# A change to a kernel

A Trainium2 kernel in Tile. Each change is traced through the code before it is run; then its result is given, and at the end why.

## The inputs

From the reference program:

~~~python
D_MODEL = 2048
BATCH = 1
SEQ = 256
DEPTH = 2
N_MIXERS = 4
EPS = 1e-6
CHUNK = 64
RET_HEADS = 8
RET_DK = D_MODEL // RET_HEADS
RET_DV = 2 * RET_DK
RET_IN = 2 * RET_HEADS * RET_DK + 2 * RET_HEADS * RET_DV
ROPE_BASE = 10000.0
CONV_WIDTH = 3
GLA_HEADS = 4
GLA_DK = D_MODEL // 2 // GLA_HEADS
GLA_DV = D_MODEL // GLA_HEADS
GLA_GATE_RANK = 16
GLA_GATE_TAU = 16.0
GLA_IN = 2 * GLA_HEADS * GLA_DK + 2 * GLA_HEADS * GLA_DV + GLA_GATE_RANK
POOL_WINDOWS = (2, 4, 8, 16)
POOL_GROUPS = len(POOL_WINDOWS)
POOL_GROUP = D_MODEL // POOL_GROUPS
D_FF = -(-8 * D_MODEL // (3 * 256)) * 256
N_RET = (DEPTH + 3) // N_MIXERS
N_CONV = (DEPTH + 2) // N_MIXERS
N_GLA = (DEPTH + 1) // N_MIXERS
N_POOL = DEPTH // N_MIXERS
kernel_name = "interleaved_hybrid_ret_conv_gla_pool_adaln"
_drawn_inputs = setup_inputs
def setup_inputs(seed: int = 0) -> dict:
    key = jax.random.key(seed)
    ks = jax.random.split(key, 20)
    D = D_MODEL
    return {
        "x": _normal(ks[0], (BATCH, SEQ, D), 1.0),
        "c": _normal(ks[1], (BATCH, D), 1.0),
        "positions": jnp.broadcast_to(jnp.arange(SEQ, dtype=jnp.int32), (BATCH, SEQ)),
        "w_mod": _normal(ks[2], (DEPTH, D, 6 * D), 0.5 * D ** -0.5),
        "b_mod": _normal(ks[3], (DEPTH, 6 * D), 0.02),
        "norm1_g": 1.0 + _normal(ks[4], (DEPTH, D), 0.02),
        "norm2_g": 1.0 + _normal(ks[5], (DEPTH, D), 0.02),
        "ret_w_in": _normal(ks[6], (N_RET, D, RET_IN), D ** -0.5),
        "ret_w_out": _normal(ks[7], (N_RET, RET_HEADS * RET_DV, D), (RET_HEADS * RET_DV) ** -0.5),
        "conv_w_in": _normal(ks[8], (N_CONV, D, 3 * D), D ** -0.5),
        "conv_w": _normal(ks[9], (N_CONV, CONV_WIDTH, D), CONV_WIDTH ** -0.5),
        "conv_w_out": _normal(ks[10], (N_CONV, D, D), D ** -0.5),
        "gla_w_in": _normal(ks[11], (N_GLA, D, GLA_IN), D ** -0.5),
        "gla_w_gate_up": _normal(ks[12], (N_GLA, GLA_GATE_RANK, GLA_HEADS * GLA_DK), GLA_GATE_RANK ** -0.5),
        "gla_b_gate": _normal(ks[13], (N_GLA, GLA_HEADS * GLA_DK), 0.02),
        "gla_w_out": _normal(ks[14], (N_GLA, GLA_HEADS * GLA_DV, D), (GLA_HEADS * GLA_DV) ** -0.5),
        "pool_w": _normal(ks[15], (N_POOL, POOL_GROUPS, POOL_GROUP, POOL_GROUP), POOL_GROUP ** -0.5),
        "pool_scale": 1.0 + _normal(ks[16], (N_POOL, D), 0.1),
        "ffn_w_in": _normal(ks[17], (DEPTH, D, 2 * D_FF), D ** -0.5),
        "ffn_w_out": _normal(ks[18], (DEPTH, D_FF, D), D_FF ** -0.5),
        "final_g": 1.0 + _normal(ks[19], (D,), 0.02),
    }
def setup_inputs(seed=0):
    import zlib
    import numpy as np
    out = dict(_drawn_inputs(seed))
    spreads = {}
    factors = {'norm1_g': 3.43, 'norm2_g': 6.381, 'final_g': 2.92}
    for name, (base, spread) in spreads.items():
        noise = np.random.default_rng([zlib.crc32(name.encode()), seed]).standard_normal(out[name].shape)
        drawn = base * np.exp(spread * noise) if base else spread * noise
        out[name] = __import__('jax').numpy.asarray(drawn.astype(out[name].dtype))
    for name, factor in factors.items():
        out[name] = (out[name] * factor).astype(out[name].dtype)
    return out
~~~

## The kernel

This version passes the check below. Parts that the changes do not touch are left out, as marked.

~~~python
import math
from contextlib import ExitStack
import numpy as np
import concourse.bass as bass
import concourse.tile as tile
from concourse import mybir
from concourse._compat import with_exitstack
F32 = mybir.dt.float32
F32R = mybir.dt.float32r
I32 = mybir.dt.int32
AF = mybir.ActivationFunctionType
ALU = mybir.AluOpType
PSUM = bass.MemoryType.PSUM
P = 128
D = 2048
S = 256
KT = D // P
DEPTH = 2
EPS = 1e-6
HEADS = 8
DK = 256
DV = 512
DFF = 5632
FT = DFF // P
CONV_W = 3
ROPE_BASE = 10000.0
CHUNK = 2048
HALF = 1024
SPANS = (((0, 1), (0, 2)), ((2, 3), (0, 6)), ((0, 1), (2, 10)), ((2, 3), (6, 12)), ((4,), (0, 16)))
HEAD_ORDER = (4, 0, 2, 1, 5, 3, 6, 7)
ROW_STEPS = (1.4, 2.0)
START_RAWS = 4
LEAD = 6
ROOTS_AT, SPREAD_AT = 1, 3
TAIL_ROWS = 6
IN_SEVEN, OUT_SEVEN, TURNS_AT, BESIDE_CB, BESIDE_SUMS = (3, 5), (2, 4, 6), 2, 40, 48
LAST_TILES = 20, 24
STORE_AT, LOAD_AT = 0, 2
LEAD_RET, LEAD_CONV, LEAD_FFN = 6, 4, 2
AHEAD = 2
MOD_LEAD = 64
MOST = 0.045
MOD_PRIO = -300
STEPS = (8, 8, 20)
RAW_BUFS = 3
PART_BUFS = 4
LEFT, ENDS, EARLIER = 8, 2, 120
Q0, K0, V0, G0 = 0, HEADS * DK, 2 * HEADS * DK, 2 * HEADS * DK + HEADS * DV
SH1, SC1, GT1, SH2, SC2, GT2 = range(6)
class Group:
    def __init__(self, cols, width=P, ks=range(KT)):
        self.items = [c if isinstance(c, tuple) else (c, width) for c in cols]
        self.cols, self.ks = [c for c, _ in self.items], list(ks)
        self.n = sum(w for _, w in self.items) // P
    def blocks(self):
        return [(k, c, w) for k in self.ks for c, w in self.items]
    def uses(self):
        return [(self, k, c, w) for k in self.ks for c, w in self.items]
def ret_in_groups():
    qkg, v = [], []
    for h in range(HEADS):
        q = [Q0 + h * DK + i * P for i in range(2)]
        k = [K0 + h * DK + i * P for i in range(2)]
        qkg.append([q, k, [(G0 + h * DV, DV)]])
        v.append(Group([V0 + h * DV], DV))
    done = [0] * HEADS
    spans = []
    for heads, (a, b) in SPANS:
        assert all(done[h] == a for h in heads)
        for h in heads:
            done[h] = b
        spans.append(Group([c for h in heads for part in qkg[h] for c in part], ks=range(a, b)))
    rest = [[Group(c, ks=range(done[h], KT)) for c in qkg[h]] for h in range(HEADS)]
    return spans, list(zip(rest, v))
def led(cols):
    return [Group(cols[:LEAD])] + [Group([c]) for c in cols[LEAD:]]
def out_groups(parts, tail, lead):
    cols = [c * P for c in range(KT)]
    out = []
    for ks in parts:
        led = cols[:lead]
        out.append([Group(led, ks=ks[:-tail])] + [Group([c], ks=ks[-tail:]) for c in led])
        out[-1] += [Group([c], ks=ks) for c in cols[lead:]]
    return out
def halves(rows):
    n = rows // P // 2
    return [range(n), range(n, 2 * n)]
def head_rows():
    n = DV // P
    ks = [n * h + i for h in HEAD_ORDER for i in range(n)]
    return [ks[: len(ks) // 2], ks[len(ks) // 2 :]]
def conv_in_groups():
    return led([part * D + j * P for j in range(KT) for part in range(3)])
def ffn_in_groups():
    n = FT // 2
    cols = [[part * DFF + j * P for j in range(s * n, (s + 1) * n) for part in range(2)] for s in range(2)]
    return [led(cols[0]), [Group([c]) for c in cols[1]]]
RET_SPANS, RET_HEADS = ret_in_groups()
FIRST_KS = SPANS[0][1][1]
RET_OUT = out_groups(head_rows(), DV // P, LEAD_RET)
CONV_IN = conv_in_groups()
CONV_OUT = out_groups([range(KT)], 1, LEAD_CONV)[0]
FFN_IN = ffn_in_groups()
FFN_OUT = out_groups(halves(DFF), 2, LEAD_FFN)
class Seven:
    n = 2 * DV // P
    def __init__(self, cols, ks):
        self.cols, self.ks = cols, list(ks)
    def blocks(self):
        (a, b), (i, j) = self.cols, self.ks
        return [(i, a, DV), (i, b, DV), (j, b, DV), (j, a, DV)]
    def uses(self):
        return [(self, None, n, DV) for n in ("B22", "B21", "T1", "T3", "B11", "T2", "T4")]
def in_pairs(cols, rows, sevens):
    return [Seven(cols, r) if i in sevens else Group(cols, DV, ks=r) for i, r in rows]
def last_in():
    n, rows = LAST_TILES[0], [(i, [2 * i, 2 * i + 1]) for i in range(KT // 2)]
    cols = [part * DFF + j * P for j in range(n - 4, n) for part in range(2)]
    firsts = [Group(cols[:LEAD])] + [Group([c]) for c in cols[LEAD:]]
    fours = [[*range(0, n - 4, 4)], [*range(n, FT, 4)]]
    return firsts, [[in_pairs([j * P, DFF + j * P], rows, IN_SEVEN) for j in js] for js in fours]
def last_out(part):
    first, n = part * LAST_TILES[0], LAST_TILES[part]
    order = list(range(n // 2))
    if not part:
        a, b = order[-2:]
        order = order[:5] + [a, order[6], b, order[5], order[7]]
    rows = [(i, [first + 2 * i, first + 2 * i + 1]) for i in order]
    out = []
    for c in range(0, D, 2 * DV):
        cols, rest = [c, c + DV], 0
        if part and c + 2 * DV == D:
            rest = TAIL_ROWS // 2
        out.append(in_pairs(cols, rows[: len(rows) - rest], OUT_SEVEN))
        if rest:
            out[-1] += [Group([col], DV, ks=[k for _, r in rows[-rest:] for k in r]) for col in cols]
    return out
LAST_FIRSTS, LAST_IN = last_in()
LAST_OUT = [last_out(part) for part in range(2)]
def in_use_order():
    for g in RET_SPANS:
        yield "ret_w_in", 0, g
    for n, h in enumerate(HEAD_ORDER):
# ... lines 144 to 149 left out
    for layer in range(DEPTH):
# ... lines 151 to 155 left out
        for part in range(2):
            ins, outs = FFN_IN[part], FFN_OUT[part]
            if layer == DEPTH - 1:
                ins, outs = sum(LAST_IN[part], [] if part else LAST_FIRSTS), sum(LAST_OUT[part], [])
            for g in ins:
                yield "ffn_w_in", layer, g
            for g in outs:
                yield "ffn_w_out", layer, g
def laid_out(arrays):
    total = sum(g.n * P * len(g.ks) for _, _, g in in_use_order())
    out = np.empty((total // CHUNK, P, CHUNK), np.float32)
    at = 0
    for key, i, g in in_use_order():
        assert not isinstance(g, Seven) or at % CHUNK == 0
        for k, c, w in g.blocks():
            o = at % CHUNK
            out[at // CHUNK, :, o : o + w] = arrays[key][i, k * P : (k + 1) * P, c : c + w]
            at += w
    assert at == total and total % CHUNK == 0
    return out
def columns(v):
    return np.ascontiguousarray(v.reshape(-1, P).T)
def table():
    inv = ROPE_BASE ** -np.linspace(0.0, 1.0, DK // 2)
    gamma = 1.0 - 2.0 ** (-5.0 - np.arange(HEADS))
    lag = np.arange(S)[None, :] - np.arange(P)[:, None]
    decay = np.where(lag >= 0, gamma[:, None, None] ** np.maximum(lag, 0), 0.0) * DK**-0.5
    parts = [inv[:, None], np.eye(P), decay.transpose(1, 0, 2).reshape(P, HEADS * S)]
    return np.ascontiguousarray(np.concatenate(parts, axis=1).astype(np.float32))
@with_exitstack
def trunk(ctx: ExitStack, tc: tile.TileContext, x_in, c_in, pos_in, w_mod, cols_in, gain_in, tab_in, w_all, out):
    nc = tc.nc
    const = ctx.enter_context(tc.tile_pool(name="const", bufs=1))
    work = ctx.enter_context(tc.tile_pool(name="work", bufs=2))
    wpool = ctx.enter_context(tc.tile_pool(name="wpool", bufs=PART_BUFS))
    ps = ctx.enter_context(tc.tile_pool(name="ps", bufs=8, space=PSUM))
    serial = [0]
    def name(s):
        serial[0] += 1
        return f"{s}_{serial[0]}"
    def tmp(tag, shape=(P, S), dtype=F32, pool=work, bufs=None):
        return pool.tile(list(shape), dtype, tag=tag, name=name(tag), bufs=bufs)
    ctx.enter_context(tc.manual_schedule(engines={mybir.EngineType.PE}))
    ones = const.tile([P, P], F32, tag="ones", name="ones")
    nc.vector.memset(ones, 1.0)
    cb = const.tile([P, D], F32, tag="cb", name="cb")
    const.tile([P, BESIDE_CB], F32, tag="beside_cb", name="beside_cb")
    x4 = [const.tile([P, 4, S], F32, tag=f"x{i}", name=f"x{i}") for i in range(0, KT, 4)]
    x = [t[:, j, :] for t in x4 for j in range(4)]
    n_cols = cols_in.shape[1]
    cols = const.tile([P, n_cols], F32, tag="cols", name="cols")
    at = [0]
    def taken(n):
        at[0] += n
        return cols[:, at[0] - n : at[0]]
# ... lines 211 to 214 left out
    tab = const.tile([P, 1 + P], F32, tag="tab", name="tab")
    inv_freq, ident = tab[:, 0:1], tab[:, 1 : 1 + P]
    half = const.tile([P, 2], F32, tag="half", name="half")
# ... lines 218 to 220 left out
    mod_a = [[const.tile([P, KT], F32, tag=f"a{l}{i}", name=f"a{l}{i}") for i in range(2)] for l in range(DEPTH)]
    mod_s = [[const.tile([P, KT], F32, tag=f"s{l}{i}", name=f"s{l}{i}") for i in range(2)] for l in range(DEPTH)]
    mod_g = [[const.tile([P, KT], F32, tag=f"g{l}{i}", name=f"g{l}{i}") for i in range(2)] for l in range(DEPTH)]
    def mod_raw(t, pool=wpool, bufs=RAW_BUFS):
        raw = pool.tile([P, CHUNK], F32, tag="raw", name=name("raw"), bufs=bufs)
        nc.sync.dma_start(raw, w_mod[t])
        return raw
    def modulation(layer, which, j):
        t = layer * 6 * KT + which * KT + j
        raw = mod_raw(t)
# ... lines 231 to 235 left out
        if which in (SC1, SC2):
            m = tmp("mcol", (P, 1), bufs=4)
            nc.gpsimd.tensor_scalar(m, total, b, 1.0, op0=ALU.add, op1=ALU.add)
            dst = mod_a[layer][norm][:, j : j + 1]
            nc.gpsimd.tensor_tensor(dst, m, gain[norm][layer][:, j : j + 1], op=ALU.mult)
        else:
            dst = (mod_s if which in (SH1, SH2) else mod_g)[layer][norm][:, j : j + 1]
            nc.gpsimd.tensor_tensor(dst, total, b, op=ALU.add)
    todo = []
    for layer in range(DEPTH):
        order = [GT1, SC2, SH2, GT2] if layer == 0 else [SC1, SH1, GT1, SC2, SH2, GT2]
        todo += [(layer, which, j) for which in order for j in range(KT)]
    n_mod = len(todo)
    todo.reverse()
    first = RET_SPANS[0].n * FIRST_KS
    early = sum(g.n * len(g.ks) for g in RET_SPANS)
    plan_mod = [(early, 0), (1024, 18), (1984, 49), (5184, n_mod)]
    units, allowed = [0], [0.0]
    def paced(n):
        units[0] += n
        due = 0
        for (a, i), (b, j) in zip(plan_mod, plan_mod[1:]):
            if units[0] >= a:
                due = min(j, i + (units[0] - a) * (j - i) // (b - a))
        allowed[0] = min(allowed[0] + n * MOST, 2.0) if n <= 64 else 0.0
        while todo and n_mod - len(todo) < due and allowed[0] >= 1.0:
            allowed[0] -= 1.0
            modulation(*todo.pop())
    def needed(layer, which, last=KT - 1):
        while any(m[:2] == (layer, which) and m[2] <= last for m in todo):
            modulation(*todo.pop())
    groups = [g for _, _, g in in_use_order()]
    order = [use for g in groups for use in g.uses()]
    order.reverse()
    ready, place, raws, fetched, n_fetched = [], [None], [], [], [0]
    in_seven, n = set(), 0
    for g in groups:
        if isinstance(g, Seven):
            in_seven.add(n // CHUNK)
        n += g.n * P * len(g.ks)
    pieces = [(i, p) for i in range(w_all.shape[0]) for p in ((2, 3, 4, 5) if i in in_seven else (0, 1))]
    def fetch():
        raw = wpool.tile([P, CHUNK], F32, tag="raw", name=name("raw"), bufs=RAW_BUFS)
        nc.sync.dma_start(raw, w_all[n_fetched[0]])
        n_fetched[0] += 1
        fetched.append(raw)
    def prepare(between=None):
        if prepared[0] == len(pieces):
            return
        block, piece = pieces[prepared[0]]
        prepared[0] += 1
        if piece in (0, 2):
            if not fetched:
                fetch()
            raws[:] = [fetched.pop(0)]
            while first <= units[0] < early and len(fetched) < RAW_BUFS - 1 and n_fetched[0] < w_all.shape[0]:
                fetch()
        whole = raws[0]
        b = [whole[:, i : i + DV] for i in range(0, CHUNK, DV)]
        raw = whole[:, :HALF] if piece in (0, 4) else whole[:, HALF:]
        if piece == 2:
            nc.vector.tensor_tensor(differences, whole[:, DV : 3 * DV], whole[:, : 2 * DV], op=ALU.subtract)
        elif piece == 3:
            raw = differences
        elif piece == 4:
            nc.vector.tensor_tensor(b[1], b[2], differences[:, :DV], op=ALU.subtract)
        elif piece == 5:
            nc.vector.tensor_tensor(b[3], b[3], b[1], op=ALU.subtract)
            raw = b[3]
        width = raw.shape[1]
        hi = wpool.tile([P, HALF], F32R, tag="hi", name=name("hi"))[:, :width]
        lo = wpool.tile([P, HALF], F32R, tag="lo", name=name("lo"))[:, :width]
        nc.scalar.copy(hi, raw)
        if between:
            between()
        if piece == 1 and ahead_now[0] > AHEAD:
            nc.scalar.mul(lo, hi.bitcast(F32), -1.0)
            nc.gpsimd.dma_start(lo, w_all[block, :, HALF:], accum_op=ALU.add)
        else:
            nc.vector.tensor_tensor(lo, raw, hi.bitcast(F32), op=ALU.subtract)
        ready.append((hi, lo, width))
    prepared, ahead_now = [0], [AHEAD]
    def take(group, k, col, width=P):
        assert order.pop() == (group, k, col, width)
        i = place[0] or 0
        if i == 0:
            if place[0] == 0:
                ready.pop(0)
            while len(ready) < 1 + ahead_now[0] * (units[0] >= first):
                n = len(ready)
                prepare()
                if len(ready) == n:
                    break
        place[0] = (i + width) % ready[0][2]
        return [t[:, i : i + width] for t in ready[0][:2]]
    def bank():
        return ps.tile([P, 2, S], F32, tag="bank", name=name("bank"))
    asides, since = [], [0]
    def ticked(n):
        since[0] += n
        if asides and since[0] >= asides[0][0]:
            asides.pop(0)[1]()
            since[0] = 0
    def product(g, act, base=0, before=None, banks=None, last=True):
        fresh = not banks
        banks = banks or [bank() for _ in g.cols]
        for k in g.ks:
            if before:
                before(k)
            h = act[k - base]
            for c, pt in zip(g.cols, banks):
                hi, lo = take(g, k, c)
                nc.tensor.matmul(
                    pt, hi, h, start=fresh and k == g.ks[0], stop=False, skip_group_check=True
                )
                nc.tensor.matmul(
                    pt[:, 1, :], lo, h[:, 0, :], start=False, stop=last and k == g.ks[-1], skip_group_check=True
                )
            ticked(len(g.cols))
        paced(len(g.cols) * len(g.ks))
        return banks
    def thrice(o, x, w, first, last):
        (hi, lo), (w_hi, w_lo) = x, w
        nc.tensor.matmul(o, hi, w_hi, start=first, stop=False)
        nc.tensor.matmul(o, hi, w_lo, start=False, stop=False)
        nc.tensor.matmul(o, lo, w_hi, start=False, stop=last)
    def half_of(h, t):
        return [h[:, i, t * P : (t + 1) * P] for i in range(2)]
    def by_token(banks, hi, lo, h, first, last, halves=range(2)):
        for t in halves:
            thrice(banks[t], half_of(h, t), (hi, lo), first, last)
# ... lines 367 to 391 left out
    def summed(pt, dst=None, at=slice(0, S)):
        low = tmp("low", bufs=3)
        nc.scalar.copy(low[:, at], pt[:, 1, at])
        dst = tmp("sum", bufs=4) if dst is None else dst
        nc.vector.tensor_tensor(dst, pt[:, 0, at], low[:, at], op=ALU.add)
        return dst
    def split(dst, src, at=slice(None)):
        nc.scalar.copy(dst[:, 0, at], src)
        nc.vector.tensor_tensor(dst[:, 1, at], src, dst[:, 0, at].bitcast(F32), op=ALU.subtract)
    def squares(acc, t, tag="acc"):
        if acc is None:
            acc = tmp(tag, bufs=1)
            nc.scalar.activation(acc, t, AF.Square)
        else:
            sq = tmp("sq", bufs=2)
            nc.scalar.activation(sq, t, AF.Square)
            nc.vector.tensor_tensor(acc, acc, sq, op=ALU.add)
        return acc
    def norm_sums(accs, between=None):
        pt = bank()
        for i, acc in enumerate(accs):
            if i and between:
                between()
            for t in range(2):
                nc.tensor.matmul(
                    pt[:, 0, t : t + 1], acc[:, t * P : (t + 1) * P], ones[:, 0:1],
                    start=i == 0 and t == 0, stop=i == len(accs) - 1, skip_group_check=True,
                )
        return pt
    def norm_roots(pt, n):
        return roots_of(pt[:, 0, 0:2], n)
    def roots_of(total, n):
        r = tmp("rs", (P, 2), bufs=4)
        nc.vector.tensor_scalar(r, total, 1.0 / n, EPS, op0=ALU.mult, op1=ALU.add)
        r2 = tmp("rs", (P, 2), bufs=4)
        nc.gpsimd.tensor_tensor(r2, r, half, op=ALU.pow)
        return r2
    def norm_spread(r):
        pb = bank()
        for t in range(2):
            nc.tensor.matmul(
                pb[:, 0, t * P : (t + 1) * P], r[:, t : t + 1].to_broadcast([P, P]), ident, start=True, stop=True
            )
        return pb[:, 0, :]
    def rstd(accs, n):
        return norm_spread(norm_roots(norm_sums(accs), n))
    def scaled(j, rb, layer, norm):
        u = tmp("u", bufs=3)
        nc.vector.scalar_tensor_tensor(
            u, x[j], mod_a[layer][norm][:, j : j + 1], rb, op0=ALU.mult, op1=ALU.mult
        )
        return u
    def shifted(h, u, j, layer, norm):
        shift = mod_s[layer][norm][:, j : j + 1]
        nc.scalar.activation(h[:, 0, :], u, AF.Identity, bias=shift)
        nc.vector.scalar_tensor_tensor(
            h[:, 1, :], u, shift, h[:, 0, :].bitcast(F32), op0=ALU.add, op1=ALU.subtract
        )
    def modulated(h, j, rb, layer, norm):
        shifted(h, scaled(j, rb, layer, norm), j, layer, norm)
    hpool = ctx.enter_context(tc.tile_pool(name="hpool", bufs=1))
    hpool.tile([P, LEFT], F32, tag="aside", name="aside")
    h_all = hpool.tile([P, (KT + 1) * (ENDS + 2 * S)], F32R, tag="h", name="h")
    hpool.tile([P, 88], F32, tag="beside", name="beside")
    def rows_at(o):
        return [
            h_all[:, o + 2 * S * j : o + 2 * S * (j + 1)].rearrange("p (a b) -> p a b", a=2) for j in range(KT)
        ]
    h = rows_at(EARLIER)
    raw_all = h_all.rearrange("p (k n) -> p k n", k=KT + 1)[:, :KT, :]
    def scaled_only(layer, norm, j):
        needed(layer, SC2 if norm else SC1, j)
        a = mod_a[layer][norm][:, j : j + 1]
        high, low = raw_all[:, j, ENDS : ENDS + S], raw_all[:, j, ENDS + S :]
        nc.scalar.activation(high, x[j], AF.Identity, scale=a)
        nc.vector.scalar_tensor_tensor(low, x[j], a, high.bitcast(F32), op0=ALU.mult, op1=ALU.subtract)
# ... lines 468 to 475 left out
        def more(n):
            while made[0] < n:
                modulated(h[made[0]], made[0], root, layer, norm)
                made[0] += 1
# ... lines 480 to 495 left out
        def total(pt, dst=None):
            low_end = tmp("end", (P, 1), bufs=4)
            nc.scalar.copy(low_end, pt[:, 1:2])
            end = tmp("end", (P, 1), bufs=4)
            nc.scalar.activation(end, pt[:, 0:1], AF.Identity, bias=low_end)
            t = tmp("low", bufs=3)
            nc.vector.tensor_tensor(t, pt[:, 2:], root, op=ALU.mult)
            dst = tmp("sum", bufs=4) if dst is None else dst
            nc.scalar.activation(dst, t, AF.Identity, bias=end)
            return dst
        return [lambda dst=None, pt=pt: total(pt, dst) for pt in banks]
    def output(groups, act, which, last, after=None, base=None):
# ... lines 508 to 529 left out
    with ExitStack() as inner:
        rm = inner.enter_context(tc.tile_pool(name="rmid", bufs=1))
        def angles():
            both = rm.tile([P, 2, S], I32, tag="mid17", name=name("angles"))
# ... lines 534 to 546 left out
            def angle():
                nc.vector.tensor_copy(ang, pos)
                nc.vector.tensor_scalar(ang, ang, inv_freq, None, op0=ALU.mult)
            def turns(turn):
                nc.vector.tensor_scalar(k, ang, 1.0 / two_pi, turn, op0=ALU.mult, op1=ALU.add)
                nc.vector.tensor_scalar(k, k, magic, None, op0=ALU.add)
                nc.vector.tensor_scalar(k, k, -magic, None, op0=ALU.add)
            def rest_of(dst, shift):
                r = ang
                for part in parts:
                    nc.vector.scalar_tensor_tensor(dst, k, -part, r, op0=ALU.mult, op1=ALU.add)
                    r = dst
                if shift:
                    nc.vector.tensor_scalar(r, r, shift, None, op0=ALU.add)
                nc.vector.tensor_scalar(r, r, 3.1415925, -3.1415925, op0=ALU.min, op1=ALU.max)
            def functions():
                for dst in (sin, cos):
                    nc.scalar.activation(dst, dst, AF.Sin)
# ... lines 565 to 568 left out
        sin = rm.tile([P, S], F32, tag="sin", name="sin")
        cos = rm.tile([P, S], F32, tag="cos", name="cos")
        ahead = {}
        free, tag_of = [f"mid{n}" for n in range(20)], {}
        def rm_tile(key, dtype=F32):
            tag_of[key] = free.pop(0)
            return rm.tile([P, 2, S], dtype, tag=tag_of[key], name=name("rm"))
        def held(key, pt):
            if key in ahead:
                nc.vector.tensor_tensor(ahead[key], ahead[key], pt, op=ALU.add)
            else:
                ahead[key] = rm_tile(key)
                nc.scalar.copy(ahead[key], pt)
        with tc.tile_pool(name="start", bufs=1) as sp:
            raws_of, totals = {}, {}
            def loaded(which, k):
                if k < KT:
                    raws_of[which, k] = mod_raw(which * KT + k, sp, START_RAWS)
            def reduced(which, k):
                if k < KT:
                    raw = raws_of.pop((which, k))
                    total = totals[which, k] = tmp("msum", (P, 1), bufs=4)
                    nc.vector.scalar_tensor_tensor(raw, raw, 1.0, cb, op0=ALU.mult, op1=ALU.mult, accum_out=total)
            def column(which, k):
                dst = (mod_a if which == SC1 else mod_s)[0][0][:, k : k + 1]
                if which == SC1:
                    scale, bias = gain[0][0][:, k : k + 1], gain_1[:, k : k + 1]
                else:
                    scale, bias = 1.0, b_mod[:, which * KT + k : which * KT + k + 1]
                nc.scalar.activation(dst, totals.pop((which, k)), AF.Identity, bias=bias, scale=scale)
                return dst
            normed_x = {}
            def norm_two(i):
                t = normed_x[i] = rm.tile([P, 2, S], F32, tag=f"mid{18 + i % 2}", name=name("two"))
                both = x4[i // 2][:, 2 * (i % 2) : 2 * (i % 2) + 2, :]
                nc.vector.tensor_tensor(t, both, rb.unsqueeze(1).to_broadcast([P, 2, S]), op=ALU.mult)
            def row(k):
                a, b = (column(SC1, k), column(SH1, k)) if k else first_cols
                t = normed_x[k // 2][:, k % 2, :]
                full = tmp("u", bufs=3)
                if k:
                    nc.scalar.activation(full, t, AF.Identity, bias=b, scale=a)
                else:
                    nc.vector.tensor_scalar(full, t, a, b, op0=ALU.mult, op1=ALU.add)
                nc.scalar.activation(h[k][:, 0, :], t, AF.Identity, bias=b, scale=a)
                return lambda: nc.vector.tensor_tensor(
                    h[k][:, 1, :], full, h[k][:, 0, :].bitcast(F32), op=ALU.subtract
                )
            def both_reduced(k):
                reduced(SC1, k + 1)
                after_scale(k)
                ahead_of(k + 2)
            def after_scale(k):
                reduced(SH1, k + 1)
                if k % 2 == 0 and k + 2 < KT:
                    norm_two(k // 2 + 1)
            def ahead_of(k):
                loaded(SC1, k)
                loaded(SH1, k)
                if k < FIRST_KS + 2:
                    fetch()
            with tc.manual_schedule(engines={mybir.EngineType.DVE, mybir.EngineType.Activation}):
                c_row = sp.tile([1, D], F32, tag="raw", name=name("raw"), bufs=START_RAWS)
# ... lines 632 to 641 left out
                eps = const.tile([P, 1], F32, tag="eps", name="eps")
# ... lines 643 to 649 left out
                def silu(i):
                    nc.scalar.activation(cb[:, 2 * S * i : 2 * S * i + 2 * S], spread_c[i], AF.Silu)
                def square(i):
                    sq = [rm.tile([P, 2, S], F32, tag=f"mid{2 * i + n}", name=name("sq")) for n in range(2)]
                    for n in range(2):
                        nc.scalar.activation(sq[n], x4[i][:, 2 * n : 2 * n + 2, :], AF.Square)
                    return sq
                def added(a, b):
                    for n in range(2):
                        nc.vector.tensor_tensor(a[n], a[n], b[n], op=ALU.add)
# ... lines 660 to 668 left out
                gain_1 = const.tile([P, KT], F32, tag="gain1", name="gain1")
# ... lines 670 to 683 left out
                def before(k):
                    low = []
                    prepare(lambda: low.append(row(k)))
                    low[0]()
# ... lines 688 to 702 left out
            def more(n):
                while due and step[0] >= due[0][0]:
                    due.pop(0)[1]()
                step[0] += n / (2.0 * HEADS)
            def span(g):
                n = g.n // 2
                return packed(
                    g, h, before=lambda k: more(n), between=lambda k: more(n), banks=[bank() for _ in range(n)]
                )
# ... lines 712 to 725 left out
        rp = inner.enter_context(tc.tile_pool(name="rpool", bufs=1))
        def rope(s, tag, ours):
            a = tmp("qa", (P, 2, S), pool=rp, bufs=1)
            nc.vector.tensor_tensor(a, s, cos.unsqueeze(1).to_broadcast([P, 2, S]), op=ALU.mult)
            b = s if ours else tmp("qs", (P, 2, S), pool=rp, bufs=1)
            nc.vector.tensor_tensor(b, s, sin.unsqueeze(1).to_broadcast([P, 2, S]), op=ALU.mult)
            nc.vector.tensor_tensor(a[:, 0, :], a[:, 0, :], b[:, 1, :], op=ALU.subtract)
            nc.vector.tensor_tensor(a[:, 1, :], a[:, 1, :], b[:, 0, :], op=ALU.add)
            dst = rp.tile([P, 2, 2, S], F32R, tag=tag, name=name(tag))
            nc.scalar.copy(dst[:, 0, :, :], a)
            nc.vector.tensor_tensor(dst[:, 1, :, :], a, dst[:, 0, :, :].bitcast(F32), op=ALU.subtract)
            return dst
        def gate(s):
            g = rp.tile([P, 2, S], F32, tag="sg", name=name("sg"), bufs=2)
            nc.scalar.activation(g, s, AF.Silu)
            return g.rearrange("p a b -> p (a b)")
        def values(head, g):
            pts = packed(g, h)
            v = rp.tile([P, 2, 2, DV], F32R, tag="v", name=name("v"))
            for t, pt in enumerate(pts):
                o = pt.rearrange("p a b -> p (a b)")
                nc.scalar.copy(v[:, t, 0, :], o)
                nc.vector.tensor_tensor(v[:, t, 1, :], o, v[:, t, 0, :].bitcast(F32), op=ALU.subtract)
            return v
        def scores(head, q, k):
            decay = rp.tile([P, S], F32, tag="decay", name=name("decay"), bufs=1)
            nc.sync.dma_start(decay, tab_in[:, 1 + P + head * S : 1 + P + (head + 1) * S])
            both = []
            for jt in range(2):
# ... lines 755 to 768 left out
                sp = rp.tile([P, 2, n], F32R, tag=f"sp{jt}", name=name("sp"))
# ... lines 770 to 772 left out
        def mixed(head, both, v, sg):
            total = tmp("osum", (P, 2), bufs=2)
            pts, os = [], []
            def outputs(t):
                pt = bank().rearrange("p a b -> p (a b)")
                pts.append(pt)
                n = 0
                for jt in range(t + 1):
                    sp = both[jt][:, :, (t - jt) * P : (t - jt + 1) * P]
                    for i, j in ((0, 0), (0, 1), (1, 0)):
                        nc.tensor.matmul(pt, sp[:, i, :], v[:, jt, j, :], start=n == 0, stop=n == 3 * t + 2)
                        n += 1
                sq = rp.tile([P, DV], F32, tag="o", name=name("sq"), bufs=2)
                nc.scalar.activation(sq, pt, AF.Square, accum_out=total[:, t : t + 1])
            def normed_outputs():
                r = roots_of(total, DV)
                for t, pt in enumerate(pts):
                    o = rp.tile([P, DV], F32, tag="o", name=name("o"), bufs=2)
                    nc.vector.scalar_tensor_tensor(o, pt, r[:, t : t + 1], sg[t], op0=ALU.mult, op1=ALU.mult)
                    os.append(o)
            def last_outputs():
                outputs(1)
                normed_outputs()
            def ends():
                turned = [bank() for _ in range(2)]
                for t, o in enumerate(os):
                    for i in range(4):
                        nc.tensor.transpose(
                            turned[i // 2][:, i % 2, t * P : (t + 1) * P], o[:, i * P : (i + 1) * P], ident
                        )
                for i in range(4):
                    n = 4 * head + i
                    mid[n] = rm_tile(("mid", n), F32R)
                    split(mid[n], turned[i // 2][:, i % 2, :])
            return list(zip(STEPS, [lambda: outputs(0), last_outputs, ends]))
# ... lines 808 to 821 left out
        def projections(head):
            q = rope(*pair(head, 0), "q", (head, 0) in ahead)
            k = rope(*pair(head, 1), "k", (head, 1) in ahead)
            v = values(head, RET_HEADS[head][1])
            sp = scores(head, q, k)
            sg = [gate(s) for s in pair(head, 2)]
            asides.extend(mixed(head, sp, v, sg))
            since[0] = 0
        def ret_out(part, last):
            after = (lambda j: scaled_only(0, 1, j)) if last else None
            acc = output(RET_OUT[part], mid, (0, GT1), last, after, base=0)
            assert not asides
            for n in range(len(mid)):
                if ("mid", n) in tag_of:
                    free.append(tag_of.pop(("mid", n)))
            return acc
# ... lines 838 to 844 left out
    mpool = mixing.enter_context(tc.tile_pool(name="mpool", bufs=1))
    def sums(g):
        (pt,) = product(g, h)
        return lambda dst=None: summed(pt, dst)
    def silu_times(a, b, g1, m):
        s = a()
        nc.scalar.activation(g1, s, AF.Silu)
        s = b()
        nc.vector.tensor_tensor(m, s, g1, op=ALU.mult)
    for part, groups in enumerate(FFN_IN):
        mid = [mpool.tile([P, 2, S], F32R, tag=f"mid{i}", name=name("mid")) for i in range(FT // 2)]
# ... lines 856 to 865 left out
    mid = [mpool.tile([P, 2, S], F32R, tag=f"mid{i}", name=name("mid")) for i in range(KT)]
    pending, done = [], 0
    for i, g in enumerate(CONV_IN):
        pending += [sums(g)] if i else normed(acc, 1, 0, g)
        while len(pending) >= 3:
            pb, pc, pu = pending[:3]
            pending = pending[3:]
            j = done
            b, c, u = pb(tmp("bsum", pool=mpool, bufs=2)), pc(), pu()
            cu = tmp("cu", (P, CONV_W - 1 + S), pool=mpool, bufs=2)
            nc.vector.memset(cu[:, : CONV_W - 1], 0.0)
            nc.vector.tensor_tensor(cu[:, CONV_W - 1 :], c, u, op=ALU.mult)
            y = tmp("y", pool=mpool, bufs=2)
            nc.vector.tensor_scalar(y, cu[:, 0:S], conv_w[0][:, j : j + 1], None, op0=ALU.mult)
            for i in range(1, CONV_W):
# ... lines 881 to 888 left out
    mpool = ctx.enter_context(tc.tile_pool(name="last", bufs=1))
    dram = ctx.enter_context(tc.tile_pool(name="dram", bufs=1, space=bass.MemoryType.DRAM))
    mpool.tile([P, 120], F32, tag="apart", name="apart")
    h = rows_at(EARLIER)
    def mids(n):
        return [mpool.tile([P, 2, 2, S], F32R, tag=f"mid{i}", name=name("mid")) for i in range(n // 2)]
    first_mid = mids(max(LAST_TILES))[: LAST_TILES[0] // 2]
    xt = [mpool.tile([P, D], F32, tag=f"xt{t}", name=f"xt{t}") for t in range(2)]
    def at(v, c):
        return v[:, c * DV : (c + 1) * DV]
    def turn(t, c):
        pt = bank().rearrange("p a b -> p (a b)")
        for j in range(4):
            nc.tensor.transpose(pt[:, j * P : (j + 1) * P], x[4 * c + j][:, t * P : (t + 1) * P], ident)
        nc.scalar.copy(at(xt[t], c), pt)
    needed(1, GT2)
    in_cb = const.tile([P, D], F32R, tag="cb", name="in_cb")
    tokens_sums = [
        v.rearrange("p (i n) -> p i n", i=2) for v in (in_cb[:, : 6 * P], in_cb[:, 6 * P : 12 * P])
    ] + [mpool.tile([P, 2, 3 * P], F32R, tag="sums_of_tokens", name="sums_of_tokens")]
    def tokens_sums_of(a11, a21, a12, a22, third, others):
        u = tmp("u512", (P, DV), pool=mpool, bufs=3)
        s1, s2, s4, s3 = [u[:, n * P : (n + 1) * P] for n in range(4)]
        nc.vector.tensor_tensor(s3, a11, a21, op=ALU.subtract)
        nc.vector.tensor_tensor(s1, a21, a22, op=ALU.add)
        nc.vector.tensor_tensor(s2, s1, a11, op=ALU.subtract)
        nc.vector.tensor_tensor(s4, a12, s2, op=ALU.subtract)
        split(third, s3)
        n = 3 * P // len(others)
        for i, dst in enumerate(others):
            split(dst, u[:, i * n : (i + 1) * n])
    def parts(both):
        return [both[:, i, t * P : (t + 1) * P] for i in range(2) for t in range(2)]
    in_sums = {}
    def made_in_sums():
        tmp("beside_sums", (P, BESIDE_SUMS), bufs=1)
        for i in IN_SEVEN:
            both = tmp("u512", (P, 2, S), pool=mpool, bufs=3)
            for n in range(2):
                k = 2 * i + n
                high, low = [h[k].bitcast(F32)[:, v, :] for v in range(2)]
                nc.vector.tensor_tensor(both[:, n, :], high, low, op=ALU.add)
            tag = "low" if in_sums else "u"
            in_sums[i] = [tmp(tag, (P, 2, P), F32R, bufs=3) for _ in range(3)]
            tokens_sums_of(*parts(both), h[2 * i][:, :, P:], in_sums[i])
    def three(v):
        return [v[:, :, n * P : (n + 1) * P] for n in range(3)]
    turns = [lambda t=t, c=c: turn(t, c) for c in range(4) for t in range(2)]
    gate_of = [at(flat[c // 2], c % 2) for c in range(4)]
    gain_of = []
    gate_row = dram.tile([KT, P], F32, tag="gate_row", name="gate_row")
    def gate_stored():
        needed(1, GT2)
        pt = bank()
        nc.tensor.transpose(pt[:KT, 0, :P], mod_g[1][1], ident)
        row = tmp("row", (KT, P), pool=mpool, bufs=1)
        nc.scalar.copy(row, pt[:KT, 0, :P])
        nc.sync.dma_start(gate_row, row)
    def spread():
        whole = gate_row.rearrange("a b -> (a b)").unsqueeze(0)
        for i in range(2):
            o = slice(i * D // 2, (i + 1) * D // 2)
            nc.sync.dma_start(flat[i], whole[:, o].broadcast_to([P, D // 2]))
    total = mpool.tile([P, 2, 4], F32, tag="total", name="total")
    sums_of = mpool.tile([P, 2], F32, tag="sums", name="sums")
    def flat_bank():
        return bank().rearrange("p a b -> p (a b)")
    def gated(t, c, v, priority):
        xs = at(xt[t], c)
        with tc.high_priority(offset=priority):
            nc.vector.tensor_tensor(v, v, gate_of[c], op=ALU.mult)
            nc.vector.tensor_tensor(xs, xs, v, op=ALU.add)
    def added(t, c, pt, last):
        u, xs = tmp("u512", (P, DV), pool=mpool, bufs=3), at(xt[t], c)
        nc.vector.tensor_tensor(u, pt, gate_of[c], op=ALU.mult)
        nc.vector.tensor_tensor(xs, xs, u, op=ALU.add)
# ... lines 965 to 969 left out
        if c == 2:
            some = sums_of[:, t : t + 1]
            nc.gpsimd.tensor_tensor(some, total[:, t, 0:1], total[:, t, 1:2], op=ALU.add)
            nc.gpsimd.tensor_tensor(some, some, total[:, t, 2:3], op=ALU.add)
            nc.gpsimd.tensor_scalar(some, some, 1.0 / D, EPS, op0=ALU.mult, op1=ALU.add)
    def sevens(g, act, base, sums, ours, banks, first, last):
        s1, s2, s4 = [[v[:, n, :] for n in range(2)] for v in sums]
        (a11, s3), (a12, a22) = [[half_of(act[k - base], t) for t in range(2)] for k in g.ks]
        p1, p5, p6, p7 = [(b, first, last) for b in banks]
        for use, x, (o, a, z) in zip(g.uses(), (s4, a12, s1, s3, a11, s2, a22), (
            (ours[0, 1], False, False), (ours[0, 0], False, False), p5, p7, p1, p6, (ours[1, 0], False, False)
        )):
            thrice(o, x, take(*use), a, z)
            if use[2] in ("B21", "T3", "T2"):
                paced(4)
        paced(4)
    def mixed_sums(banks):
        p1, p5, p6, p7 = banks
        u1, u3 = at(flat[3], 0), at(flat[3], 1)
        u2, u4 = [tmp("u512", (P, DV), pool=mpool, bufs=3) for _ in range(2)]
        nc.scalar.copy(u1, p1)
        nc.vector.tensor_tensor(u2, p6, u1, op=ALU.add)
        nc.vector.tensor_tensor(u3, p7, u2, op=ALU.add)
        nc.vector.tensor_tensor(u4, p5, u3, op=ALU.add)
        nc.vector.tensor_tensor(u2, p5, u2, op=ALU.add)
        return {(0, 0): u1, (1, 0): u3, (1, 1): u4, (0, 1): u2}
# ... lines 996 to 1011 left out
    waiting = []
    def gathered(groups, act, base, sums, beside=None, mixed=None):
        ours = {(t, j): flat_bank() for t in range(2) for j in range(2)}
        banks, n = [], len(sums)
        for i, g in enumerate(groups):
            if beside:
                beside(i)
            if i == TURNS_AT and waiting:
                waiting.pop(0)()
            if isinstance(g, Seven):
                n -= 1
                banks = banks or [flat_bank() for _ in range(4)]
                of = sums[(g.ks[0] - base) // 2]
                sevens(g, act, base, of, ours, banks, n == len(sums) - 1, n == 0)
                if not n:
                    extra = mixed_sums(banks)
                    if mixed:
                        mixed(extra)
                continue
            if len(g.cols) == 1:
                tail = TAIL_ROWS if g is groups[-1] else 0
                late, j = [], g.cols[0] // DV % 2
                for k in g.ks:
                    weights = take(g, k, *g.items[0])
                    rows = (act[k - base], False, k == g.ks[-1])
                    if tail:
                        late.append((*weights, *rows))
                    else:
                        by_token([ours[t, j] for t in range(2)], *weights, *rows)
                    paced(g.n)
                for t in range(2):
                    for args in late:
                        by_token([ours[t, j] for t in range(2)], *args, halves=[t])
                    added(t, g.cols[0] // DV, ours[t, j], True)
                    if tail:
                        stored(t)
                continue
            for k in g.ks:
                for j, item in enumerate(g.items):
                    ends = i == 0 and k == g.ks[0], g is groups[-1] and k == g.ks[-1]
                    by_token([ours[t, j] for t in range(2)], *take(g, k, *item), act[k - base], *ends)
                paced(g.n)
        return ours, extra
    def last_input(groups, pairs, seven):
        ours, extra = gathered(groups, h, 0, in_sums)
        for (t, j), pt in ours.items():
            nc.vector.tensor_tensor(extra[t, j], pt, extra[t, j], op=ALU.add)
        ms = []
        for t in range(2):
            m = extra[t, 0]
            nc.scalar.activation(m, m, AF.Silu)
            nc.vector.tensor_tensor(m, m, extra[t, 1], op=ALU.mult)
            ms.append(m)
        def turned():
            for n, (dst, of) in enumerate(zip(pairs, seven)):
                pt = bank()
                for i in range(2):
                    for t, m in enumerate(ms):
                        c = slice((2 * n + i) * P, (2 * n + i + 1) * P)
                        nc.tensor.transpose(pt[:, i, t * P : (t + 1) * P], m[:, c], ident)
                if of is not None:
                    both = tmp("u512", (P, 2, S), pool=mpool, bufs=3)
                    nc.scalar.copy(both, pt)
                nc.scalar.copy(dst[:, :, 0, :], pt)
                nc.vector.tensor_tensor(dst[:, :, 1, :], pt, dst[:, :, 0, :].bitcast(F32), op=ALU.subtract)
                if of is not None:
                    tokens_sums_of(*parts(both), dst[:, 0, :, P:], [of])
        waiting.append(turned)
    def last_output(part, c, groups, act, base):
        final = part and c
        def beside(i):
            if not part and not c and i == STORE_AT:
                gate_stored()
            if not part and not c and i == LOAD_AT:
                spread()
            if part and not c and i == LOAD_AT:
                last_gain = hpool.tile([P, D], F32, tag="h", name="last_gain")
                nc.sync.dma_start(last_gain, gain_in.broadcast_to([P, D]))
                gain_of.extend(at(last_gain, v) for v in range(4))
        def mixed(extra):
            for (t, j), v in extra.items():
                gated(t, c + j, v, 0)
        sums = {i: three(v) for i, v in zip(OUT_SEVEN, tokens_sums)}
        ours, extra = gathered(groups, act, base, sums, beside, mixed if final else None)
        if final:
            return
        for (t, j), pt in ours.items():
            nc.vector.tensor_tensor(extra[t, j], pt, extra[t, j], op=ALU.add)
        for (t, j), v in extra.items():
            gated(t, c + j, v, MOD_PRIO)
            if part:
                xs, n = at(xt[t], c + j), c + j
                nc.scalar.activation(v, xs, AF.Square, accum_out=total[:, t, n : n + 1])
                nc.vector.tensor_tensor(xs, xs, gain_of[n], op=ALU.mult)
    def first_rows(pairs):
        pending, done = [], 0
        for i, g in enumerate(LAST_FIRSTS):
            pending += [sums(g)] if i else normed(acc, 1, 1, g)
            while len(pending) >= 2:
                both = tmp("u512", (P, 2, S), pool=mpool, bufs=3)
                g1, m = both[:, 0, :], both[:, 1, :]
                silu_times(*pending[:2], g1, m)
                pending = pending[2:]
# ... lines 1115 to 1117 left out
                turn_of()
    for part in range(2):
        n = LAST_TILES[part] // 2
        mid = mids(LAST_TILES[part]) if part else first_mid
        if not part:
            first_rows(mid[-2:])
            made_in_sums()
            ahead_now[0] = AHEAD + 1
        for i, groups in enumerate(LAST_IN[part]):
            seven = [tokens_sums[OUT_SEVEN.index(q)] if q in OUT_SEVEN else None for q in (2 * i, 2 * i + 1)]
            last_input(groups, mid[2 * i : 2 * i + 2], seven)
        act = [mid[k // 2][:, k % 2] for k in range(2 * n)]
        for c, groups in enumerate(LAST_OUT[part]):
            last_output(part, 2 * c, groups, act, part * LAST_TILES[0])
    assert not todo
def kernel(**inputs):
    import concourse.bacc as bacc
    from concourse.bass_utils import run_bass_kernel_spmd
    a = {k: np.asarray(v) for k, v in inputs.items()}
# ... lines 1137 to 1148 left out
    }
    arrays["w_all"] = laid_out(a)
    nc = bacc.Bacc("TRN2", target_bir_lowering=False, num_devices=1)
    aps = {
        k: nc.dram_tensor(k, v.shape, mybir.dt.from_np(v.dtype), kind="ExternalInput").ap() for k, v in arrays.items()
    }
    out = nc.dram_tensor("out", (2, P, D), F32, kind="ExternalOutput").ap()
    with tile.TileContext(nc) as tc:
        trunk(
            tc,
            *[aps[k] for k in ("x_in", "c_in", "pos_in", "w_mod", "cols_in", "gain_in", "tab_in", "w_all")],
            out,
        )
# ... lines 1162 to 1165 left out
~~~

## The check

Each version is built for the chip and then run in the instruction-level simulator with its race detector on. The run must end, and the outputs must be finite and agree with the reference within bounds. A version can fail by a data race, a semaphore race, a deadlock, NaN or inf, wrong values, a read of memory that it has not written, or a refusal by the build. The simulator fills memory that was never written with NaN and refuses most reads of bytes that still belong to an earlier tile. Tile gives a tile its slot at its first write; tiles of one tag take their slots in the order in which the code first writes them, while other ready work may be reordered; a deadlock over slots is found when the kernel is built. The race detector takes semaphore waits and drains, with what follows from them, as order. Queue order serves between TensorE's matmuls and transposes, except in the row-tile case below; on another engine it does not order a compute instruction's write after an earlier compute instruction's read, whatever the distance. It also counts as data races, when nothing orders them, two engines on one PSUM bank and 32-partition quadrant, reads included; two matmuls from different row tiles of one tiling mode into one bank and quadrant; and two Pool instructions in which different Q7 cores both read or both write the same 16 partitions, the cores being counted from each operand's start partition. A wait on an engine's compute instruction covers its earlier compute instructions. Most reads of SBUF or PSUM bytes last written under another tensor's name are refused, padding included.

## Change 1, to the kernel above

~~~diff
--- before.py
+++ after.py
@@ -33,7 +33,7 @@
 LEAD = 6
 ROOTS_AT, SPREAD_AT = 1, 3
 TAIL_ROWS = 6
-IN_SEVEN, OUT_SEVEN, TURNS_AT, BESIDE_CB, BESIDE_SUMS = (3, 5), (2, 4, 6), 2, 40, 48
+IN_SEVEN, OUT_SEVEN, TURNS_AT, BESIDE_CB, BESIDE_SUMS = (3, 4, 6), ((2, 4, 5, 6), (2, 4, 6, 8)), 2, 40, 48
 LAST_TILES = 20, 24
 STORE_AT, LOAD_AT = 0, 2
 LEAD_RET, LEAD_CONV, LEAD_FFN = 6, 4, 2
@@ -131,7 +131,7 @@
         cols, rest = [c, c + DV], 0
         if part and c + 2 * DV == D:
             rest = TAIL_ROWS // 2
-        out.append(in_pairs(cols, rows[: len(rows) - rest], OUT_SEVEN))
+        out.append(in_pairs(cols, rows[: len(rows) - rest], OUT_SEVEN[part]))
         if rest:
             out[-1] += [Group([col], DV, ks=[k for _, r in rows[-rest:] for k in r]) for col in cols]
     return out
@@ -273,7 +273,10 @@
         if isinstance(g, Seven):
             in_seven.add(n // CHUNK)
         n += g.n * P * len(g.ks)
+    last_block = min(in_seven) - IN_SEVEN[0]
     pieces = [(i, p) for i in range(w_all.shape[0]) for p in ((2, 3, 4, 5) if i in in_seven else (0, 1))]
+    def low_by_dma(block, piece):
+        return piece == 1 and block >= last_block
     def fetch():
         raw = wpool.tile([P, CHUNK], F32, tag="raw", name=name("raw"), bufs=RAW_BUFS)
         nc.sync.dma_start(raw, w_all[n_fetched[0]])
@@ -308,9 +311,9 @@
         nc.scalar.copy(hi, raw)
         if between:
             between()
-        if piece == 1 and ahead_now[0] > AHEAD:
+        if low_by_dma(block, piece):
             nc.scalar.mul(lo, hi.bitcast(F32), -1.0)
-            nc.gpsimd.dma_start(lo, w_all[block, :, HALF:], accum_op=ALU.add)
+            nc.gpsimd.dma_start(lo, w_all[block, :, piece * HALF : (piece + 1) * HALF], accum_op=ALU.add)
         else:
             nc.vector.tensor_tensor(lo, raw, hi.bitcast(F32), op=ALU.subtract)
         ready.append((hi, lo, width))
@@ -904,8 +907,9 @@
     needed(1, GT2)
     in_cb = const.tile([P, D], F32R, tag="cb", name="in_cb")
     tokens_sums = [
-        v.rearrange("p (i n) -> p i n", i=2) for v in (in_cb[:, : 6 * P], in_cb[:, 6 * P : 12 * P])
-    ] + [mpool.tile([P, 2, 3 * P], F32R, tag="sums_of_tokens", name="sums_of_tokens")]
+        [v.rearrange("p (i n) -> p i n", i=2)] for v in (in_cb[:, : 6 * P], in_cb[:, 6 * P : 12 * P])
+    ] + [[mpool.tile([P, 2, 3 * P], F32R, tag="sums_of_tokens", name="sums_of_tokens")]]
+    single_sums = [in_cb[:, n * P : (n + 2) * P].rearrange("p (i n) -> p i n", i=2) for n in (12, 14)]
     def tokens_sums_of(a11, a21, a12, a22, third, others):
         u = tmp("u512", (P, DV), pool=mpool, bufs=3)
         s1, s2, s4, s3 = [u[:, n * P : (n + 1) * P] for n in range(4)]
@@ -922,17 +926,20 @@
     in_sums = {}
     def made_in_sums():
         tmp("beside_sums", (P, BESIDE_SUMS), bufs=1)
+        for tag, n in (("u", 3), ("low", 3), ("sum", 4)):
+            single_sums.extend(tmp(tag, (P, 2, P), F32R, bufs=n) for _ in range(n))
         for i in IN_SEVEN:
             both = tmp("u512", (P, 2, S), pool=mpool, bufs=3)
             for n in range(2):
                 k = 2 * i + n
                 high, low = [h[k].bitcast(F32)[:, v, :] for v in range(2)]
                 nc.vector.tensor_tensor(both[:, n, :], high, low, op=ALU.add)
-            tag = "low" if in_sums else "u"
-            in_sums[i] = [tmp(tag, (P, 2, P), F32R, bufs=3) for _ in range(3)]
+            in_sums[i] = [single_sums.pop() for _ in range(3)]
             tokens_sums_of(*parts(both), h[2 * i][:, :, P:], in_sums[i])
+        if single_sums[2:]:
+            tokens_sums.append([single_sums.pop() for _ in range(3)])
     def three(v):
-        return [v[:, :, n * P : (n + 1) * P] for n in range(3)]
+        return [v[0][:, :, n * P : (n + 1) * P] for n in range(3)] if len(v) == 1 else v
     turns = [lambda t=t, c=c: turn(t, c) for c in range(4) for t in range(2)]
     gate_of = [at(flat[c // 2], c % 2) for c in range(4)]
     gain_of = []
@@ -1075,7 +1082,7 @@
                 nc.scalar.copy(dst[:, :, 0, :], pt)
                 nc.vector.tensor_tensor(dst[:, :, 1, :], pt, dst[:, :, 0, :].bitcast(F32), op=ALU.subtract)
                 if of is not None:
-                    tokens_sums_of(*parts(both), dst[:, 0, :, P:], [of])
+                    tokens_sums_of(*parts(both), dst[:, 0, :, P:], of)
         waiting.append(turned)
     def last_output(part, c, groups, act, base):
         final = part and c
@@ -1091,7 +1098,7 @@
         def mixed(extra):
             for (t, j), v in extra.items():
                 gated(t, c + j, v, 0)
-        sums = {i: three(v) for i, v in zip(OUT_SEVEN, tokens_sums)}
+        sums = {i: three(v) for i, v in zip(OUT_SEVEN[part], tokens_sums)}
         ours, extra = gathered(groups, act, base, sums, beside, mixed if final else None)
         if final:
             return
@@ -1124,7 +1131,8 @@
             made_in_sums()
             ahead_now[0] = AHEAD + 1
         for i, groups in enumerate(LAST_IN[part]):
-            seven = [tokens_sums[OUT_SEVEN.index(q)] if q in OUT_SEVEN else None for q in (2 * i, 2 * i + 1)]
+            due = OUT_SEVEN[part]
+            seven = [tokens_sums[due.index(q)] if q in due else None for q in (2 * i, 2 * i + 1)]
             last_input(groups, mid[2 * i : 2 * i + 2], seven)
         act = [mid[k // 2][:, k % 2] for k in range(2 * n)]
         for c, groups in enumerate(LAST_OUT[part]):
~~~

### Trace

1. Hunks in order.
- `IN_SEVEN` becomes (3, 4, 6); `OUT_SEVEN` becomes one tuple per part: (2, 4, 5, 6) and (2, 4, 6, 8).
- `last_out` indexes `OUT_SEVEN[part]`, which changes the weight layout and use order.
- `last_block` and `low_by_dma` replace the test on `ahead_now`; the DMA slice is written with `piece`. Touches `lo` and `w_all`.
- `tokens_sums` becomes a list of lists; `single_sums` starts with two views of `in_cb`, columns 12P to 16P.
- `made_in_sums` takes ten tiles from tags "u", "low" and "sum" and appends a fourth entry to `tokens_sums`.
- `three`, the `tokens_sums_of` call in `turned`, `sums` in `last_output`, and `seven` in the main loop follow the new shapes.

2. Layout. A Seven has n = 8 and two rows: 8·128·2 = 2048 elements, one CHUNK. A plain pair of 512-wide columns over two rows is 4·512 = 2048. `LAST_FIRSTS` is 8·16·128 = 16384, eight chunks. The tail is two groups of 6·512, three chunks, and comes last. Swapping plain pairs for Sevens therefore moves no boundary, so `assert not isinstance(g, Seven) or at % CHUNK == 0` depends on the same offsets as before.

3. Are all the Sevens present in every column group? The input rows are 0..7 and hold 3, 4, 6. Output part 0 has order `[0,1,2,3,4,8,6,9,5,7]`, with Sevens 2, 4, 6, 5. Part 1 has rows 0..11; its last column keeps `rows[:9]` = 0..8, so row 8 is still inside. `gathered` starts with n = `len(sums)` = 3 or 4. The first Seven gets n = 2 of 3 or 3 of 4, so `first` is true; the last gets n = 0. Groups at index 0 and at the end are plain (0 and 7, or 0 and 11), or the tail, so `ours` gets its start and stop. The accumulation flags close.

4. Weight pieces. A Seven's uses total 7·512 = 3584; pieces 2, 3, 4, 5 give 1024+1024+1024+512 = 3584. Input pairs 3 and 4 are now adjacent, so `differences` is rewritten by piece 2 of the second soon after the first. Its earlier readers are `nc.scalar.copy(hi, raw)` and the subtract of piece 3, then the piece 4 subtract, all traced before it, and Tile records that write after read. `raws[:] = [fetched.pop(0)]` holds one raw at a time against three slots, and ready pieces reach at most 4 against `PART_BUFS = 4`. No cycle forms.

5. `last_block`. `min(in_seven)` is the block of input pair 3 of the first column group, and each pair is one block, so subtracting `IN_SEVEN[0]` = 3 gives pair 0's block. Blocks of `LAST_FIRSTS` come earlier and stay on the VectorE route. Blocks prepared ahead while `first_rows` runs may now use the DMA. The slice is `[HALF : 2*HALF]`, the same bytes as the old one. ScalarE writes `lo` = −hi, then the accumulating DMA issued from gpsimd adds the raw weights. The Trainium skill's DMA page allows accumulate only through SWDGE, which this is, and warns that a write between its read and write is lost; `lo` has one earlier writer, traced before, and its readers are the later matmuls, so Tile orders both. The raw half remains unchanged in DRAM, and piece 1 belongs only to plain blocks.

6. Count of `single_sums`. Two views plus 3+3+4 make 12. Three input Sevens pop 9; three are left, `single_sums[2:]` is non-empty, and the last three go to `tokens_sums`, making 4 entries. The pops give pair 3: three "sum" tiles; pair 4: "sum", "low", "low"; pair 6: "low", "u", "u"; the fourth entry: "u" and both `in_cb` views. The `extend` generator runs at once, so nothing is late-bound. View bounds are 12P..14P and 14P..16P = 2048, equal to D, and do not overlap 0..12P.

7. Do those tags starve anyone? All slots of "low" (3) and "sum" (4), and two of "u" (3), stay held through both parts' inputs. Printed users are `scaled`, `row`, `summed` and `total`; in the last section these run inside `first_rows`. Its eight pending columns are consumed in pairs, four times, leaving none before `made_in_sums()`. `gathered`, `mixed_sums`, `turned`, `gated` and `last_output` make no new tile of these tags. "u" and "low" were already fully held before; "sum" is the newly exhausted tag. The left-out lines of `added` and `stored` cannot be seen; no printed line after this point takes "sum". Each old slot was 256 fp32 = 1024 bytes, and [P, 2, P] is the same, so the pool does not grow.

8. First writes. The fourth entry's "u" tile is first written only in `turned` for part 0, pair 6. It needs one of three slots, the other two being held by pair 6 of the input, so one is free. `in_cb` takes the slot of `cb` at its first write, after `needed(1, GT2)` has traced the last readers of `cb`; both new views are written under `in_cb`. Every sum tile is filled by `split` before its Seven reads it.

9. `tokens_sums_of` shapes. `n = 3 * P // len(others)` is 384 for `[v]` and 128 for three tiles; u's columns are in order s1, s2, s4, and `sevens` unpacks `s1, s2, s4`. `three` returns slices of `v[0]` or the three tiles. All are [P, 128] stationary operands in F32R. The order matches.

10. Overwriting `third`. For input pairs the second token half of `h[6]`, `h[8]` and `h[12]` becomes s3. `LAST_FIRSTS` used these rows before; both parts thereafter use Sevens there, reading `(a11, s3)`. For outputs `dst[:, 0, :, P:]` is overwritten for pairs that are Sevens in all columns of that part, and part 1 has new `mid` tiles. With `due` chosen by the current part, no plain pair sees s3.

11. Timing of `turned`. Part 0 has four inputs: pairs 0..7, with 8 and 9 from `first_rows`. Pair 2 comes from i = 1, pairs 4 and 5 from i = 2, pair 6 from i = 3. The last `turned` runs in output column 0 before group 2; pair 6 is used at position 6. Part 1 has i = 0..5 and pair 8 from i = 4. Indices into the four entries are 0..3. In part 1 the fourth entry is rewritten after part 0's matmuls, ordered by tile dependencies.

12. "u512" and banks. Pairs 4 and 5 in one `turned` now take four "u512" tiles in sequence over three slots: both, u, both, u. Each is freed by its own readers. `u2` and `u4` of the previous `mixed_sums` are freed once m is formed in `u1`, `u3`, so none waits on a later step. `turned` writes two banks before `ours` (4) plus `banks` (4) fill all eight; the turn banks are freed by copies that depend only on those transposes. The input turn at i == 2 still precedes the first Seven at 3 and the overwriting of `u1` at 6.

13. Names. `due` at trunk level is also the closure of `more` in the start section, rebound only after that section's calls have been traced. `OUT_SEVEN` has no printed use left in the old form.

14. Values. One more input Seven and one or two more output Sevens repeat the same identity with hi/lo splits; rounding grows slightly and the identity is exact. The left-out `differences` and `flat` are not altered.

15. Forecast: no fault found. The riskiest new access is the use of every "sum" slot; it closes on `pending = pending[2:]` leaving none before `made_in_sums()`. The residual doubt is a left-out user of that tag. A pass is expected.

Verdict before the run: it passes the check (chance of passing: 84 in 100).

### Result

The version passed the check. It also gave the right result on a Trainium2 chip.

## Why change 1 passed

A near version deadlocked:

~~~text
DeadlockException: Deadlock detected!
Tile last_gain_23198 (needed by I-23199, InstDMACopy from kernel.py::1096) is waiting for a slot of tag 'h' of pool 'hpool' (bufs=1); all of that tag's slots are held by h_97.
Tile bank_3751_20285 (needed by I-20286, InstMatmult from kernel.py::1078) is waiting for a slot of tag 'bank' of pool 'ps' (bufs=8); all of that tag's slots are held by bank_3727_20193, bank_3728_20194, bank_3729_20195, bank_3730_20196, bank_3737_20235, bank_3738_20236, bank_3739_20237, bank_3740_20238.
[cut]
~~~

From that version to this one:

~~~diff
--- before.py
+++ after.py
@@ -34,5 +34,5 @@
 ROOTS_AT, SPREAD_AT = 1, 3
 TAIL_ROWS = 6
-IN_SEVEN, OUT_SEVEN, TURNS_AT, BESIDE_CB, BESIDE_SUMS = (3, 4, 6), ((1, 3, 4, 6), (1, 3, 5, 7)), 2, 40, 48
+IN_SEVEN, OUT_SEVEN, TURNS_AT, BESIDE_CB, BESIDE_SUMS = (3, 4, 6), ((2, 4, 5, 6), (2, 4, 6, 8)), 2, 40, 48
 LAST_TILES = 20, 24
 STORE_AT, LOAD_AT = 0, 2
~~~

The tightest place is the PSUM pool: eight "bank" slots. In `gathered`, `ours` takes four, and the first Seven takes four more at `banks = banks or [flat_bank() for _ in range(4)]`. Those eight stay held until the column group ends or `mixed_sums` reads them. The deferred `turned` also needs banks, and it is issued at `if i == TURNS_AT and waiting:`, with `TURNS_AT` 2. So no Seven may stand before position 2. Here the first output Seven is at position 2 in both parts, and the `waiting.pop(0)()` line stands above `if isinstance(g, Seven):` in the same pass. The two turn banks are taken while only `ours` holds four, six in all, and the copies and subtracts that read them release them. Input Sevens start at 3.

The near version has (1, 3, 4, 6) and (1, 3, 5, 7). Its first Seven is at position 1, so all eight slots are held when `turned` comes. The message fits: a bank needed by an `InstMatmult` waits while eight banks, in two runs of four, hold the tag. Counted from the hunk headers of change 1, line 1078 is the `nc.tensor.transpose` in `turned`, so that is the waiter; the two runs match the four of `ours` and the four of `banks`. The wait of `last_gain` on `h_97` is likely a consequence, since later input matmuls still read `h`. The rule comes from the code and the message.

The trace in hindsight. The forecast was right. Step 12 decided it: "`turned` writes two banks before `ours` (4) plus `banks` (4) fill all eight". It spelled out only the input turn at 2 against a Seven at 3, and left out that the output Seven stands at 2 itself, safe because the pop precedes it. Step 15 ranked the "sum" slots as riskiest; the near run points to the banks.

Step 14 is loose: "one or two more output Sevens"; each part goes from three to four, one more each. Step 7 counts `row` among the users that run inside `first_rows`; the printed `row` runs only in the start section, which does not change its conclusion. Step 12 has the turn banks freed by copies alone; the VectorE subtract in `turned` reads them too.

The pass settles the doubts of steps 7 and 13, which rested partly on left-out lines (users of "sum", the start section's `due`), and the slot and chunk-layout worries of steps 2, 4 and 8.

To carry over. When a change moves which groups take extra PSUM banks, compare the first such position with the position where deferred work takes a bank, and read their order within the same loop pass. Count the bank slots held at that moment.
